# A change to a kernel

A Trainium2 kernel in raw Bass. Each change is traced through the code before it is run; then its result is given, and at the end why.

## The inputs

From the reference program:

~~~python
D_MODEL = 1024
BATCH = 1
SEQ = 256
DEPTH = 2
DEC_BATCH = 8
DEC_SEQ = 1
PAST_LEN = 256
PAGE_SIZE = 128
N_HEADS = 8
N_KV_HEADS = 2
HEAD_DIM = 64
GROUP = N_HEADS // N_KV_HEADS
Q_W = N_HEADS * HEAD_DIM
KV_W = N_KV_HEADS * HEAD_DIM
CMP_BLOCK = 32
CMP_STRIDE = 16
CMP_HIDDEN = 128
SEL_BLOCK = 64
N_SEL = 8
WINDOW = 512
Q_BLOCK = 128
ROPE_THETA = 10000.0
SSM_WIDTH = D_MODEL // 2
SSM_GROUP = 16
SSM_GROUPS = SSM_WIDTH // SSM_GROUP
SSM_STATE = 64
SSM_CHUNK = 128
D_FF = 11 * D_MODEL // 4
CONV_W = 3
PLE_DIM = 256
EPS = 1e-6
NEG_INF = -1e30
FORCE_SCORE = 1e9
SCALE = HEAD_DIM ** -0.5
SPLIT_SIZES = (Q_W, KV_W, KV_W, KV_W, KV_W, KV_W, KV_W, 3 * N_HEADS, SSM_WIDTH, D_MODEL, D_MODEL)
N_IN = sum(SPLIT_SIZES)
kernel_name = 'nsa_s5_hybrid_decode_step'
~~~

The reference program's inputs, by name, type and shape:

~~~text
x_prompt: float32 [1, 256, 1024]
x_sample: float32 [8, 1, 1024]
cache_cmp: float32 [2, 20, 128, 2, 2, 64]
cache_sel: float32 [2, 20, 128, 2, 2, 64]
cache_win: float32 [2, 8, 256, 2, 2, 64]
state_ssm_re: float32 [2, 8, 32, 64]
state_ssm_im: float32 [2, 8, 32, 64]
state_conv: float32 [2, 8, 2, 2816]
page_table: int32 [8, 2]
p_prompt: float32 [2, 1, 256, 256]
p_sample: float32 [2, 8, 1, 256]
g_attn: float32 [2, 1024]
w_in: float32 [2, 1024, 3864]
g_q: float32 [2, 64]
g_kc: float32 [2, 64]
g_ks: float32 [2, 64]
g_kw: float32 [2, 64]
cmp_wk1: float32 [2, 32, 64, 128]
cmp_pek: float32 [2, 32, 64]
cmp_wk2: float32 [2, 128, 64]
cmp_wv1: float32 [2, 32, 64, 128]
cmp_pev: float32 [2, 32, 64]
cmp_wv2: float32 [2, 128, 64]
ssm_a_re: float32 [2, 32, 64]
ssm_a_im: float32 [2, 32, 64]
ssm_log_dt: float32 [2, 32]
ssm_b_re: float32 [2, 32, 64, 16]
ssm_b_im: float32 [2, 32, 64, 16]
ssm_c_re: float32 [2, 32, 16, 64]
ssm_c_im: float32 [2, 32, 16, 64]
ssm_d: float32 [2, 32, 16]
w_a: float32 [2, 512, 1024]
w_glu1: float32 [2, 512, 1024]
w_glu2: float32 [2, 512, 1024]
w_o: float32 [2, 1024, 1024]
g_ffn: float32 [2, 1024]
w_up: float32 [2, 1024, 5632]
conv_w: float32 [2, 3, 2816]
conv_b: float32 [2, 2816]
w_down: float32 [2, 2816, 1024]
g_ple: float32 [2, 1024]
w_ple_gate: float32 [2, 1024, 1024]
w_ple: float32 [2, 256, 1024]
~~~

## The kernel

This version passes the check below. Parts that the changes do not touch are left out, as marked.

~~~python
from contextlib import ExitStack
import concourse.bass as bass
from concourse import mybir
F32 = mybir.dt.float32
I32 = mybir.dt.int32
ALU = mybir.AluOpType
ACT = mybir.ActivationFunctionType
AX = mybir.AxisListType.X
ds = bass.ds
P = 128
D, DEPTH, SEQ, NB = 1024, 2, 256, 8
NT = SEQ + NB
KD = D // P
H, KV, HD = 8, 2, 64
QW, KVW = H * HD, KV * HD
# ... lines 16 to 19 left out
ST = NG * NS_ // P
NQ = ST // 2
HALF = SEQ // 2
UW = HALF + NB
FF = 2816
KF = FF // P
PLE = 256
QKV = QW + 6 * KVW + 3 * H
U0, GA0 = QKV, QKV + SSMW
EPS = 1e-6
SCALE = HD ** -0.5
NEG = -1e30
NSEQ = NB + 1
KEYS = 2 * (PAST + 1) + NCMP
NEW0, CMP0 = 2 * PAST, 2 * PAST + 2
XR = 2 * NSEQ + 1
INV2PI = 0.15915494309189535
CONSTS, EARLY = 9, 7
ROUND = 12582912.0
PI2_A, PI2_B, PI2_C = 6.28125, 0.0019350051879882812, 3.0199157663446332e-07
SLOT = 2240
SLOTS = 5
QW_CHUNKS = [(256 * i, 256) for i in range(4)] + [(1024, 280)]
GATES_AT = ((8, 14), (5, 8))
U_AT = 2
B_AT = (2, None)
SUM_AT = (0, 0)
LAG = (3, 1)
STEPS_AT = ((3, 5, 6, 7, 8, 9, 10, 12), (3, 4, 5, 6, 7, 8, 9, 10))
# ... lines 49 to 61 stand in the diff
SQUARES_AT = ((13, 13), (12, 13))
PLAIN_UP = 2
PAIRS = KD // 2
HT = NT // 2
ACT_PRO, DVE_PRO = 4, 6
BANKS, ACT_BANKS = 3, 4
def offsets(stages):
    at, out = 0, {}
    for name, n in stages:
        out[name] = at
        at += n
    return out, at
def act_stages(L):
    own, coming = L == 0, L + 1 < DEPTH
    return offsets((
        ("qkv", 3 * len(QW_CHUNKS) + 2 * NB + 4 + 4 * own + 2 * len(GATES_AT[L])), ("pe", 1), ("states", 1),
        ("gates_rotary", 2), ("turn_qk", 9), ("cmp", 1), ("hidden", 2),
        ("v_cmp", 3), ("glu_softmax", 2), ("s_probs", 2), ("glu_out", 2), ("p_cmp", 1), ("s_out", 1), ("p_probs", 2 * H + len(GATES_IN_HEADS) + 2 * len(GLU_IN_HEADS)), ("glu", KD - EARLY_GLU), ("conv", 1),
        ("ple_in", 2), ("up", PLAIN_UP), ("gate_rows", 1), ("next_b", 4 * coming), ("ple", KD), ("ple_gate", KD if coming else 3)))
def dve_stages(L):
# ... lines 82 to 88 stand in the diff
V_AT, V_SIZE = zip(*(dve_stages(L) for L in range(DEPTH)))
A_BASE = [ACT_PRO + sum(A_SIZE[:L]) for L in range(DEPTH + 1)]
V_BASE = [DVE_PRO + sum(V_SIZE[:L]) for L in range(DEPTH + 1)]
def act_jobs(L, stage, n=0):
    return A_BASE[L] + A_AT[L][stage] + n
def dve_jobs(L, stage, n=0):
    return V_BASE[L] + V_AT[L][stage] + n
def c_taken(L):
    return dve_jobs(0, "c", 2) if L == 0 else dve_jobs(L - 1, "down", 3 * 3 + 3)
def params_taken(L):
    return 6 if L == 0 else dve_jobs(L - 1, "down", 3 + 1)
def direct_taken(L):
    return dve_jobs(0, "k0", 1) if L == 0 else dve_jobs(L - 1, "direct", 1)
JOBS = 3 * len(QW_CHUNKS)
def qkv_jobs(L, j):
    return min(j + 1, JOBS) + max(0, j + 1 - LAG[L]) + 4 * (j >= U_AT) + 4 * (L == 0 and j >= B_AT[0]) + sum(2 - (g == 14) for g in GATES_AT[L] if g <= j) + (14 in GATES_AT[L] and j >= 16)
def caches_turned(L, s):
    j = 2 * s + 1 + LAG[L]
    return act_jobs(L, "qkv", qkv_jobs(L, j - 1) + (j < JOBS) + 1)
def up_bank(L, f, b):
    return dve_jobs(L, "up", PLAIN_UP + 3 * (f - PLAIN_UP) + b + 1)
def down_bank(L, i, b):
    return dve_jobs(L, "down", 3 * i + b + 1 + ((i > 0) + 2 * (i > 2)) * (L + 1 < DEPTH))
def shared(L, c):
    return L + 1 < DEPTH and c >= SHARED_FROM
def sums_made(L, c):
    return c - SHARED_FROM + 1 if shared(L, c) else L * SHARED_FROM + c + 1
def h_after_out(L, k):
    return L * (KD - OUT_PAIRS) + (k // 2 + 1 if k < 2 * OUT_PAIRS else k - OUT_PAIRS + 1)
def probs_turned(L, u):
    return act_jobs(L, "p_probs", u + 1 + sum(v <= u for v in GATES_IN_HEADS) + 2 * sum(v <= u for v in GLU_IN_HEADS))
def weight_chunks(L):
    names = []
    for i in range(5):
        names += [("qkv", i)]
        if i == U_AT // 3:
            names += [("u", j) for j in range(2)]
        if 3 * i + 2 in GATES_AT[L]:
# ... lines 127 to 133 stand in the diff
    names += [("w_o", i) for i in range(4)]
    names += [("up", i) for i in range(22)]
    names += [("down", i) for i in range(DOWN_CHUNKS)]
    names += [("ple", i) for i in range(2)]
    names += [("ple_gate", i) for i in range(4)]
    return names
V_LOADS = 16 * (NB * PAGES + 2)
CHUNKS = [weight_chunks(L) for L in range(DEPTH)]
NCH = len(CHUNKS[0])
UP_AT = [CHUNKS[L].index(("up", 0)) for L in range(DEPTH)]
GATE_AT = CHUNKS[DEPTH - 1].index(("ple_gate", 0))
OUT_AT = [CHUNKS[L].index(("w_o", 0)) for L in range(DEPTH)]
DOWN_AT = [CHUNKS[L].index(("down", 0)) for L in range(DEPTH)]
BLOCK_GATE_AT = [[CHUNKS[L].index(("gate", i)) for i in BLOCK_GATES] for L in range(DEPTH)]
SUMMED = 1 + KF - PLAIN_UP
def trunk(nc, A, C, O):
    ctx = ExitStack()
    with ctx:
        def sb(name, shape, dt=F32):
            return ctx.enter_context(nc.sbuf_tensor(name, shape, dt))
        def sem(name):
            return ctx.enter_context(nc.semaphore(name))
        ring = sb("ring", [P, SLOTS, SLOT])
        hT = sb("hT", [P, KD, NT])
        xn = sb("xn", [P, KD, NT])
        z = sb("z", [P, 3, QKV])
        vpast = sb("vpast", [P, 2, NB, PAGES, KVW])
        R1 = sb("R1", [P, KF * NT])
        kall = sb("kall", [P, NB * KEYS])
        sg = sb("sg", [P, 2, KD, NT])
# ... lines 164 to 166 left out
        PT = sb("PT", [P, 2, 2, 2, SEQ])
        pcwf = sb("pcw", [P, 8 * UW])
# ... lines 169 to 231 left out
        HH = pcwf[:].rearrange("p (b i c t) -> p b i c t", b=2, i=2, c=2)
# ... lines 233 to 249 left out
        sgf = sg[:].rearrange("p g k t -> p (g k t)")
        XS = sgf[:, 0:4 * PAIRS * HT].rearrange("p (j k t) -> p j k t", j=4, k=PAIRS)
        XT2 = sgf[:, 2112:2112 + 4 * PAIRS * HT].rearrange("p (j k t) -> p j k t", j=4, k=PAIRS)
        hg2 = [(aT[:, k, :] if k < 4 else CL[:].rearrange("p r k c -> p (r k c)")[:, NT * (k - 4):NT * (k - 3)] if k < 7 else
                CT[:].rearrange("p r k c -> p (r k c)")[:, 0:NT]) for k in range(KD)]
        bpads = [x[:, 0:2048].rearrange("p (r i e g c) -> p r i e g c", r=2, i=ST, e=2, g=2) for x in (sgf, vpf)]
        bw = [x[:, 256 * j:256 * j + 256].rearrange("p (i c) -> p i c", i=ST) for x in (W1f, W2f, Gf) for j in range(2)]
        BT = sgf[:, 2112:4160].rearrange("p (r q n) -> p r q n", r=2, q=NQ)
        bst = sgf[:, 2112:2624].rearrange("p (r i c) -> p r i c", r=2, i=ST)
        cst_c = sgf[:, 2624:3136].rearrange("p (r k s) -> p r k s", r=2, k=4)
        cpad = sgf[:, 3136:4160].rearrange("p (r k g s) -> p r k g s", r=2, k=4, g=2)
        p_rows = kall[:, FF:FF + 3 * PLE].rearrange("p (t k) -> p t k", t=3)
        pT = kall[:, FF + 3 * PLE:FF + 3 * PLE + 2 * NT].rearrange("p (k t) -> p k t", k=2)
        plT = sg[:, 0]
        z_sq = (sgf[:, 2112:3008], sgf[:, 3008:3904], aT[:].rearrange("p k t -> p (k t)")[:, 0:896])
        rope = sgf[:, 2640:4176]
        qT = aT[:, :, 0:SEQ]
        hgT = [(uT, aT)[j // 4][:, j % 4, :] for j in range(KD)]
        def unit(u):
            return u // 4, u // 2 % 2, u % 2
        turned = (PT[:], vpf[:, 0:8 * SEQ].rearrange("p (g b k q) -> p g b k q", g=KV, b=2, k=2))
        def S(u):
            at, nk = (0, SEQ, 2 * SEQ, 4 * SEQ)[u % 4], P * (unit(u)[1] + 1)
            return Sf[:, at:at + 2 * nk].rearrange("p (b k) -> p b k", b=2)
        ang = Sf[:, 0:24 * ST].rearrange("p (w k i) -> p w k i", w=3, k=8)
        hg = Sf[:, 0:4 * NSEQ * NCMP].rearrange("p (v n) -> p v n", v=2)
        PTf = PT[:].rearrange("p a b c q -> p (a b c q)")
        kst = PTf[:, 0:1024].rearrange("p (b v g k) -> p b v g k", b=2, v=2, g=PAGES)
        cst = PTf[:, 1024:2048].rearrange("p (b x) -> p b x", b=2)
        SS = R1[:, 3072:3072 + KEYS]
        PTs = R1[:, 0:7 * P + 32]
        o_rows = R1[:, 960:1216]
        SPf = R1[:, 1216:1728]
        early_tanh = R1[:, 1856:1856 + 2 * NT].rearrange("p (b t) -> p b t", b=2)
        early_glu = R1[:, 1856 + 2 * NT:1856 + 4 * NT].rearrange("p (b t) -> p b t", b=2)
        SP_ = SPf.rearrange("p (h n) -> p h n", h=16)[:, :, 0:NCMP]
        pcmp = pcwf[:, 0:512]
        vprompt = R1[:, 1728:1856]
        vcmp = R1[0:NCMP, 4320:5472].rearrange("p (s k) -> p s k", s=NSEQ)
# ... lines 289 to 295 stand in the diff
        pair_corner, pair_first = PTf[:, 1584:1584 + HT], PTf[:, 1716:1716 + HT]
        tg = PTf[:, 0:2 * NT].rearrange("p (b t) -> p b t", b=2)
        cv = PTf[:, 2 * NT:4 * NT].rearrange("p (b t) -> p b t", b=2)
        gcol = PTf[:, 4 * NT:4 * NT + 10 * KF].rearrange("p (t f) -> p t f", f=KF)
        cvT = PTf[:, 4 * NT + 10 * KF:4 * NT + 30 * KF].rearrange("p (t f) -> p t f", f=KF)
        ident = c_id[:]
        bankA = [ctx.enter_context(nc.psum_tensor(f"bank_act{i}", [P, 512], F32)) for i in range(ACT_BANKS)]
        banksV = ctx.enter_context(nc.psum_tensor("bank_dve", [P, BANKS, 512], F32))
        bankV = [banksV[:, i, :] for i in range(BANKS)]
        bankO = ctx.enter_context(nc.psum_tensor("bank_o", [P, 512], F32))
        consts_in, early_in = sem("consts_in"), sem("early_in")
        x_in, x1_in, x2_in, ident_in = sem("x_in"), sem("x1_in"), sem("x2_in"), sem("ident_in")
        hg_ready, rr_ready = sem("hg_ready"), sem("rr_ready")
        weights_in = [sem(f"weights_in{i}") for i in range(SLOTS)]
        weights_used = sem("weights_used")
        act_ready, act_freed = sem("act_ready"), sem("act_freed")
        dve_ready, dve_freed = sem("dve_ready"), sem("dve_freed")
        dve_step, pool_step = sem("dve_step"), sem("pool_step")
        params_in, more_in = sem("params_in"), sem("more_in")
        g_in = sem("g_in")
        smat_in = sem("smat_in")
        h0_in = sem("h0_in")
        k_in = [sem("k_in0"), sem("k_in1")]
        kw_in = [sem("kw_in0"), sem("kw_in1")]
        v_in = sem("v_in")
        cmp_in = [sem("cmp_in0"), sem("cmp_in1")]
        rows_out, cmp_out = sem("rows_out"), sem("cmp_out")
# ... lines 323 to 351 left out
        first_copied, halves_ready, old_ready = sem("first_copied"), sem("halves_ready"), sem("old_ready")
# ... lines 353 to 362 left out
        pair_made, pair_tanh = sem("pair_made"), sem("pair_tanh")
        b_diff_ready, b_sum_ready = sem("b_diff_ready"), sem("b_sum_ready")
# ... lines 365 to 383 left out
        def down_sums(c):
            n = DOWN_PARTS[c % 3][1] // 2
            flat = vpf[:, 0:4 * P * n] if c == 0 else (zf, sgf)[c % 2][:, 0:4 * P * n]
            return flat.rearrange("p (j k n) -> p j k n", j=4, k=n)
        def act_sums(p):
            flat, at = (kall, 512 + 396 * p) if p < 5 else (zf, 2100 + 396 * (p - 5)) if p < 9 else (pcwf, 396 * (p - 9))
# ... lines 390 to 396 left out
        def _(sp):
# ... lines 398 to 426 left out
            for L in range(DEPTH):
                for m, (name, i) in enumerate(CHUNKS[L]):
# ... lines 429 to 461 left out
                    elif name == "gate":
                        put(KD, 256, 0, 256, cols("w_in", 0, KD, GA0 + 256 * i, 256)(L))
                    elif name == "w_a":
                        for g in range(KV):
                            w = A["w_a"].rearrange("l (g c d) n -> d (l g) c n", g=KV, c=4)
                            put(4, 512, 0, 512, w[:, ds(L * KV + g, 1), :, 512 * i:512 * i + 512]
                                .rearrange("d a c n -> d (a c) n"), slice(64 * g, 64 * g + 64))
                    elif name == "glu":
                        put(4, 256, 0, 512, cols("w_glu1", 0, 4, 256 * i, 256)(L))
                        put(4, 256, 256, 512, cols("w_glu2", 0, 4, 256 * i, 256)(L))
                    elif name == "w_o":
                        put(KD, 256, 0, 256, cols("w_o", 0, KD, 256 * i, 256)(L))
# ... lines 474 to 491 left out
            for c0, c1, freed, count in ((0, 512, dve_freed, dve_jobs(DEPTH - 1, "result", 2)), (512, 768, act_freed, A_BASE[DEPTH] + 1),
# ... lines 493 to 495 left out
        def dmas_of(name):
            return 2 if name in ("cmp", "w_a", "glu", "up") else 1
# ... lines 498 to 500 left out
        def _(pool):
            def await_(what, count):
                pool.wait_ge(what, count)
            with nc.allow_non_contiguous_dma(reason="short rows"):
# ... lines 505 to 525 left out
                for L in range(DEPTH):
# ... lines 527 to 614 left out
                    for i in range(OUT_PAIRS):
# ... lines 616 to 670 left out
        def _(pe):
            def run(L, program, base_a, base_v):
# ... lines 673 to 680 left out
                def dve_bank():
                    n = n_v[0]
                    n_v[0] += 1
                    if n >= BANKS or base_v is not None:
                        count = (base_v if base_v is not None else 0) + (n - BANKS + 1 if n >= BANKS else 0)
                        pe.wait_ge(dve_freed, count)
                    return bankV[n % BANKS]
# ... lines 688 to 762 left out
            def layer(L, act_bank, dve_bank, next_chunk, mm):
# ... lines 764 to 800 left out
                n_drive = [V_AT[L]["drive"]]
                def drive(q):
                    if q == 0:
                        pe.wait_ge(act_freed, act_jobs(L, "qkv", qkv_jobs(L, B_AT[0] if L == 0 else U_AT)))
                    at = n_drive[0] % BANKS, (n_drive[0] + 1) % BANKS
# ... lines 806 to 808 left out
                    banks = [bankV[i] for i in sorted(at)]
# ... lines 810 to 861 left out
                def block_gates_direct(i, bank):
                    next_chunk()
                    w = block_gate_weights(L, i)
                    product(bank[:, 0:HT], w[1, 1], x_quarter(xn, 1, 1))
                    product(bank[:, HT:2 * HT], w[1, 2], x_quarter(xn, 2, 1))
                def block_gates_rest(i, bank):
                    w, done = block_gate_weights(L, i), L * len(BLOCK_GATES) + i + 1
                    pe.wait_ge(xb_sums_ready, L + 1)
                    pe.wait_ge(b_second_ready, done)
                    product(bank[:, 2 * HT:3 * HT], GS[1], XB[1]).then_inc(dve_ready, 1)
                    bank = dve_bank()
                    pe.wait_ge(b_sum_ready, done)
                    product(bank[:, 0:HT], GS[0], XB[0])
                    pe.wait_ge(b_diff_ready, done)
                    product(bank[:, HT:2 * HT], GS[2], XB[2]).then_inc(dve_ready, 1)
                    bank = dve_bank()
                    pe.wait_ge(b_fourth_ready, done)
                    product(bank[:, 0:HT], GS[3], x_quarter(xn, 2, 2))
                    product(bank[:, HT:2 * HT], w[2, 2], XB[3]).then_inc(dve_ready, 1)
                for jobs in range(2 * NB + LAG[L]):
# ... lines 882 to 922 left out
                    if jobs in STEPS_AT[L]:
                        drive(STEPS_AT[L].index(jobs))
# ... lines 925 to 950 left out
                    last.then_inc(act_ready, 1)
                    if t < 2:
                        gates(2)
                if L == 0:
                    pe.wait_ge(consts_in, 16 * CONSTS)
                pe.wait_ge(gates_ready, L + 1)
                pe.matmul(dve_bank()[:, 0:24], c_sel[:], bg[0:NB, 2, :], start=True, stop=True).then_inc(dve_ready, 1)
                bank = act_bank()
                for t in range(2):
                    for w in range(4):
                        for a in range(2):
                            c = w * P + t * HD
                            last = pe.matmul(bank[HD * a:HD * a + HD, c:c + HD], z[:, t, QW + HD * w:QW + HD * w + HD], ident[:, a:P:2],
                                             start=True, stop=True)
                last.then_inc(act_ready, 1)
                bank_pair = dve_bank()
                block_gates_direct(0, bank_pair)
                block_gates_rest(0, bank_pair)
                pe.wait_ge(act_freed, act_jobs(L, "cmp", 1))
                for v in range(2):
                    if v == 1:
                        bank_pair = dve_bank()
                        block_gates_direct(1, bank_pair)
                        block_gates_rest(1, bank_pair)
                    w = next_chunk()[:, 0:16 * P].rearrange("p (j f) -> p j f", j=16)
                    bank = act_bank()
# ... lines 977 to 982 stand in the diff
                n = NSEQ * NCMP
                for r in range(2):
                    for g in range(KV):
                        last = pe.matmul(bank[64 * g:64 * g + 64, 256 * r:256 * r + n], w2[:, r, :], hg[:, 0, n * g:n * g + n],
                                         start=True, stop=True)
                last.then_inc(dve_ready, 1)
                pe.wait_ge(act_freed, act_jobs(L, "hidden", 2))
                for j in range(3):
                    bank = act_bank()
                    for i in range(3 if j < 2 else 2):
                        for g in range(KV):
                            c = (g * NSEQ + 3 * j + i) * NCMP
                            last = pe.matmul(bank[0:NCMP, (2 * i + g) * HD:(2 * i + g + 1) * HD], hg[:, 1, c:c + NCMP], w2[:, 2, :],
                                             start=True, stop=True)
                    for i in range(4 if j == 2 else 0):
                        for g in range(KV):
                            c = NSEQ * KV * NCMP + (g * NSEQ + NB) * NCMP
                            last = pe.matmul(bank[32 * i:32 * i + 32, 256 + HD * g:256 + HD * g + HD], Sf[:, c:c + 32], w2[:, 2, :],
                                             start=True, stop=True)
                    last.then_inc(act_ready, 1)
                pe.wait_ge(kcmp_ready, L + 1)
                for c0, n in ((0, 2 * PAST), (NEW0, KEYS - NEW0)):
                    bank = dve_bank()
                    for odd in range(2):
                        for j in range(4):
                            s = 2 * j + odd
# ... lines 1009 to 1100 left out
                for u in range(2 * H):
                    if u in GATES_IN_HEADS:
                        gates(1)
                    if u in GLU_IN_HEADS:
                        early_glu_tile(GLU_BEFORE + GLU_IN_HEADS.index(u))
                    turn_probs(u)
                    if u % 2 == 0 and u + 5 < 2 * H:
# ... lines 1108 to 1111 left out
                head_out(H // 2 - 1)
# ... lines 1113 to 1121 left out
                for o in range(EARLY_GLU, KD):
# ... lines 1123 to 1136 left out
                for i in range(OUT_PAIRS):
                    next_chunk()
                    w, s = out_weights(L, i), WS[:, i % 2]
                    done = L * OUT_PAIRS + i + 1
# ... lines 1141 to 1155 left out
                for i in range(KD // 2 - OUT_PAIRS):
# ... lines 1157 to 1331 left out
        def _(act_):
            n = [0]
            def fn(out, in_, func=ACT.Copy, **kw):
                return act_.activation(out, in_, func, **kw)
# ... lines 1336 to 1377 left out
            def std(L, i):
                if i < 2:
                    fn(warm[:], c_bias[:, 1:2], ACT.Sqrt)
                act_.wait_ge(dve_ready, dve_jobs(L, f"norm{i}", 1))
                bank = bankV[V_AT[L][f"norm{i}"] % BANKS]
# ... lines 1383 to 1389 left out
            for L in range(DEPTH):
# ... lines 1391 to 1500 left out
                        if jobs == SQUARES_AT[L][t]:
                            z_squares(t)
                    if jobs == ROOT_AT[L]:
                        act_.wait_ge(hvar_ready, L + 1)
                        fn(ss[:, 0:2, :], ss[:, 0:2, :], ACT.Sqrt)
                        fn(ss[0:NB, 2, :], ss[0:NB, 2, :], ACT.Sqrt).then_inc(hstd_ready, 1)
                bank = take(base)
                for v in range(2):
                    last = fn(XT[:, v, :, 2 * NSEQ, :].rearrange("p j (r n) -> p r n j", n=2),
                              bank[:, 16 * v:16 * v + 16].rearrange("p (n j) -> p n j", j=8).unsqueeze(1).broadcast_to([P, 8, 2, 8]))
                last.then_inc(act_freed, 1)
                act_.wait_ge(act_freed, act_jobs(L, "pe", 1))
                fn(bg[:, 0:2, :], z[:, 0:2, 1280:QKV], ACT.Tanh, scale=0.5)
                fn(bg[0:NB, 2, :], z[0:NB, 2, 1280:QKV], ACT.Tanh, scale=0.5).then_inc(gates_tanh, 1)
                bank = take(base)
                fn(st_out[:], bank[:, 0:2 * P].rearrange("p (r n) -> p r n", r=2))
                fn(fin_out[:], bank[0:ST, 2 * P:4 * P].rearrange("p (r n) -> p r n", r=2)).then_inc(act_freed, 1)
                gates(2)
                for t in range(2):
                    fn(qT[:, :, P * t:P * t + P], take(base)[:].rearrange("p (c q) -> p c q", c=4)).then_inc(act_freed, 1)
                    fn(kT[:, :, P * t:P * t + P], take(base)[:, 0:2 * P].rearrange("p (b q) -> p b q", b=2)).then_inc(act_freed, 1)
                    gates(2)
                bank = take(base)
                for g in range(KV):
                    own = qpad[64 * g:64 * g + 64, :].rearrange("p (s x) -> p s x", s=NB)
                    fn(own[:, :, 4 * g:4 * g + 4], bank[64 * g:64 * g + 64, 0:4 * NB].rearrange("p (c s) -> p s c", c=4))
# ... lines 1527 to 1534 stand in the diff
                    fn(sg[:, 1, even, :], pair_out[:, 0, :], ACT.Tanh, scale=0.5)
                    fn(sg[:, 1, odd, 0:HT], pair_out[:, 1, HT:NT], ACT.Tanh, scale=0.5)
                    fn(sg[:, 1, odd, HT:NT], pair_corner, ACT.Tanh, scale=0.5).then_inc(pair_tanh, 1)
                def early_glu_out(o):
                    if o >= 2:
                        act_.wait_ge(glu_merged, L * EARLY_GLU + o - 1)
                    fn(early_tanh[:, o % 2, :], take(base)[:, 0:NT], ACT.Tanh, scale=0.5).then_inc(act_freed, 1)
                    fn(early_glu[:, o % 2, :], take(base)[:, 0:NT]).then_inc(act_freed, 1)
                pair_first_copy(0)
                gate_tile[0] += 2 * len(BLOCK_GATES)
                act_.wait_ge(y_taken, L * NQ + NQ + 2)
                for k in range(4):
                    fn(uT[:, k, :], uT[:, k, :], ACT.Gelu_apprx_tanh).then_inc(y_gelu, 1)
                pair_tanhs(0)
                for v in range(2):
                    if v == 1:
                        pair_first_copy(1)
                        pair_tanhs(1)
                    bank = take(base)
# ... lines 1554 to 1559 stand in the diff
                fn(vcmp[:, 6:NB, :], bank[0:NCMP, 0:2 * KVW].rearrange("p (s d) -> p s d", s=2))
                fn(vprompt, bank[:, 2 * KVW:3 * KVW]).then_inc(act_freed, 1)
                act_.wait_ge(s_max, L + 1)
                for b in range(2):
                    fn(SS[:, PAST * b:PAST * b + PAST], SS[:, PAST * b:PAST * b + PAST], ACT.Exp, bias=sq4[:, 4 + b:5 + b],
                       accum_out=sq4[:, 8 + b:9 + b])
                    fn(SS[:, NEW0 + b:NEW0 + b + 1], SS[:, NEW0 + b:NEW0 + b + 1], ACT.Exp, bias=sq4[:, 4 + b:5 + b])
                fn(SS[:, CMP0:KEYS], SS[:, CMP0:KEYS], ACT.Exp, bias=sq4[:, 6:7], accum_out=sq4[:, 10:11]).then_inc(s_exp, 1)
                def exps(u):
                    act_.wait_ge(p_max, L * 2 * H + u + 1)
                    for b in range(2):
                        last = fn(S(u)[:, b], S(u)[:, b], ACT.Exp, bias=mx[:, u % 4, b:b + 1],
                                  accum_out=sums[:, u % 4, b:b + 1])
                    last.then_inc(p_exp, 1)
                exps(0)
                act_.wait_ge(c_arg, L + 1)
                fn(SP_, SP_, ACT.Exp).then_inc(c_exp, 1)
                early_glu_out(0)
                fn(PTs[:, 0:4 * P], take(base)[:]).then_inc(act_freed, 1)
                bank = take(base)
                fn(PTs[0:NCMP, 4 * P:5 * P], bank[0:NCMP, 0:P])
                fn(PTs[0:NB, 5 * P:7 * P], bank[0:NB, P:3 * P]).then_inc(act_freed, 1)
                exps(1)
                early_glu_out(1)
                exps(2)
                act_.wait_ge(o_ready, L * 5 + 1)
                fn(o_rows, bankO[:, 0:2 * P]).then_inc(o_taken, 1)
# ... lines 1587 to 1592 left out
                for u in range(2 * H):
                    if 0 < u < 2 * H - 2:
                        exps(u + 2)
                    if u in GATES_IN_HEADS:
                        gates(1)
                    if u in GLU_IN_HEADS:
                        early_glu_out(GLU_BEFORE + GLU_IN_HEADS.index(u))
# ... lines 1600 to 1607 left out
                for o in range(EARLY_GLU, KD):
                    if o >= EARLY_GLU + 2:
# ... lines 1610 to 1618 left out
                for i in range(OUT_PAIRS):
                    act_.wait_ge(dve_ready, dve_jobs(L, "w_o", 3 * i + 1))
                    fn(first_out, bankV[(V_AT[L]["w_o"] + 3 * i) % BANKS][:, 0:HT]).then_inc(first_copied, 1)
                    squares(L, 1, h_added, lambda k: h_after_out(L, k), (2 * i, 2 * i + 1))
                squares(L, 1, h_added, lambda k: h_after_out(L, k), range(2 * OUT_PAIRS, KD))
# ... lines 1624 to 1643 left out
                for f in range(PLAIN_UP, KF):
                    act_.wait_ge(dve_ready, up_bank(L, f, 0))
                    fn(first_product, bankV[(V_AT[L]["up"] + PLAIN_UP + 3 * (f - PLAIN_UP)) % BANKS][:, 0:HT]).then_inc(first_copied, 1)
# ... lines 1647 to 1652 left out
                for i in range(KD // 2):
                    act_.wait_ge(dve_ready, down_bank(L, i, 0))
                    fn(first_down, bankV[(down_bank(L, i, 0) - 1 - V_BASE[L]) % BANKS][:, 0:HT]).then_inc(first_copied, 1)
# ... lines 1656 to 1668 left out
                if L + 1 == DEPTH:
# ... lines 1670 to 1672 left out
                    for i in range(2):
                        act_.wait_ge(dve_ready, dve_jobs(L, f"gate_pair{i}", 1))
                        fn(first_down, bankV[V_AT[L][f"gate_pair{i}"] % BANKS][:, 0:HT]).then_inc(first_copied, 1)
# ... lines 1676 to 1693 left out
            act_.wait_ge(dve_freed, dve_jobs(DEPTH - 1, "result", 3))
            act_.dma_start(y_sample.rearrange("s a d -> s (a d)"), xrows[0:NB, 2, :]).then_inc(y_out, 16)
        @block.vector
        def _(dve):
            n, step = [0], [0]
            def take(base):
                dve.wait_ge(dve_ready, base + (n[0] + 1))
                n[0] += 1
                return bankV[(n[0] - 1) % BANKS]
# ... lines 1703 to 1720 left out
            def prep_steps(L):
                dve.wait_ge(params_in, L * 128 + 112)
                dve.tensor_copy(ssm_rows[:, 2, :].rearrange("p (g n) -> p g n", g=2),
                                dt_rows[:].unsqueeze(2).broadcast_to([ST, 2, NS_])).then_inc(dt_rows_ready, 1)
# ... lines 1725 to 1797 left out
                link(tt(li, cr, bw_, MUL))
                tt(lr, p0, p1, ADD)
                link(tt(li, p2, li, SUB))
            def prep_direct(L, base):
                skip = W1f[:, 0:256].rearrange("p (q c) -> p q c", q=NQ)
                link(tt(skip, prm2[:, L, 24:32].unsqueeze(2).broadcast_to([P, NQ, 32]), c_eye[:].unsqueeze(1).broadcast_to([P, NQ, 32]), MUL))
                bank = take(base)
                for i in range(2):
                    a = 64 * i
                    last = tt(skip[a:a + 32], bank[a:a + 32, 0:256].rearrange("p (q c) -> p q c", q=NQ), skip[a:a + 32], ADD)
                last.then_inc(dve_freed, 1)
                dve.wait_ge(dve_freed, base + n[0])
                link(tt(KD_.rearrange("p q (j c) -> p q j c", j=4), skip.unsqueeze(2).broadcast_to([P, NQ, 4, 32]),
                        c_qmask[:].unsqueeze(1).unsqueeze(3).broadcast_to([P, NQ, 4, 32]), MUL))
                dve.tensor_copy(h0[:].rearrange("p r x -> p (r x)"), take(base)[:, 0:2 * P]).then_inc(dve_freed, 1)
                dve.wait_ge(dve_freed, base + n[0])
                def over(x):
                    return x.unsqueeze(1).broadcast_to([P, NB, ST])
                w = [[x[:, P * r:P * r + P] for r in range(2)] for x in (W1f, W2f)]
                for r in range(2):
                    for x, a, j in ((w[0][r], abr, r), (w[1][r], abi, 1 - r)):
                        last = tt(x.rearrange("p (s i) -> p s i", s=NB), h0[:, j].rearrange("p (s i) -> p s i", s=NB), over(a), MUL)
                link(last)
                for r in range(2):
                    last = tt(h0[:, r], w[0][r], w[1][r], ADD if r else SUB)
                link(last)
            dve.wait_ge(ident_in, 32)
# ... lines 1825 to 1837 stand in the diff
            prep_angles(0)
            dve.sem_inc(h_done, KD)
            for L in range(DEPTH):
                n[0] = 0
                base = V_BASE[L]
                prm = prm2[:, L]
                def norm(i):
                    take(base)
                    dve.wait_ge(std_ready, L * 3 + i + 1)
                    if i == 0:
                        dve.reciprocal(rr[:, 0:2], rr[:, 0:2])
                        dve.reciprocal(rr[0:NB, 2:3], rr[0:NB, 2:3])
                        dve.reciprocal(rr[64:64 + NB, 2:3], rr[64:64 + NB, 2:3]).then_inc(rr_ready, 1)
                    dve.reciprocal(rstd[:], rstd[:]).then_inc(dve_freed, 1)
                    dve.wait_ge(dve_freed, base + n[0])
                    for k in range(KD):
                        if i < 2:
                            tt(xn[:, k, :], hgT[k], rstd[:], MUL).then_inc(normed, 1)
                        else:
                            stt(xn[:, k, :], hT[:, k, :], prm[:, KD * i + k:KD * i + k + 1], rstd[:], MUL, MUL).then_inc(normed, 1)
                norm(0)
                if L == 0:
                    dve.wait_ge(early_in, 16 * EARLY)
                if L == 0:
                    prep_products(0)
                    prep_pads(0)
                    prep_drive(0)
# ... lines 1865 to 1868 left out
                for q in range(NQ):
                    dve.wait_ge(rot_ready, L * NQ + q + 1)
                    lo, hi = sorted((n[0] % BANKS, (n[0] + 1) % BANKS))
# ... lines 1872 to 1900 left out
                def parts(t):
                    m = P if t < 2 else NB
                    return m, z[0:m, t, 0:QW].rearrange("p (h d) -> p h d", h=H), \
# ... lines 1904 to 1914 left out
                for t in range(3):
                    m, zq, zk = parts(t)
                    tt(zq, zq, ss[0:m, t, 0:H].unsqueeze(2).broadcast_to([m, H, HD]), MUL)
                    link(tt(zk, zk, ss[0:m, t, H:14].rearrange("p (j g) -> p j g", j=3).unsqueeze(3).broadcast_to([m, 3, KV, HD]), MUL))
                    tt(zq, zq, gains[0:m, 0:1, :].broadcast_to([m, H, HD]), MUL)
                    link(tt(zk, zk, gains[0:m, 1:4, :].unsqueeze(2).broadcast_to([m, 3, KV, HD]), MUL))
                    qc, qs = (rope[0:m, 512 * j:512 * j + 512].rearrange("p (h d) -> p h d", h=H) for j in range(2))
# ... lines 1922 to 1925 left out
                    tt(qc, zq, co.unsqueeze(1).broadcast_to([m, H, HD]), MUL)
                    for a, b in ((0, hf), (hf, 0)):
                        tt(qs[:, :, a:a + hf], zq[:, :, b:b + hf], si[:, a:a + hf].unsqueeze(1).broadcast_to([m, H, hf]), MUL)
# ... lines 1929 to 1939 left out
                def more_pair_sums(i):
                    m = L * NCH + BLOCK_GATE_AT[L][i]
                    done = L * len(BLOCK_GATES) + i + 1
                    w = block_gate_weights(L, i)
                    dve.wait_ge(weights_in[m % SLOTS], slot_count(m))
                    tt(GS[2], w[1, 1], w[2, 1], SUB).then_inc(b_diff_ready, 1)
                    tt(GS[0], w[2, 1], w[2, 2], ADD).then_inc(b_sum_ready, 1)
                    dve.wait_ge(b_diff_ready, done)
                    tt(GS[1], w[2, 2], GS[2], SUB).then_inc(b_second_ready, 1)
                    dve.wait_ge(b_second_ready, done)
                    tt(GS[3], w[1, 2], GS[1], SUB).then_inc(b_fourth_ready, 1)
                def add_pair(i):
                    second = pair_out[:, :, HT:NT]
                    bank = take(base)
                    if i > 0:
                        dve.wait_ge(pair_tanh, L * len(BLOCK_GATES) + i)
                    dve.wait_ge(first_copied, L * FIRSTS + i + 1)
                    tt(pair_out[:, :, 0:HT], pair_first.unsqueeze(1).broadcast_to([P, 2, HT]), bank[:, HT:3 * HT].rearrange("p (r t) -> p r t", r=2), ADD).then_inc(dve_freed, 1)
                    dve.wait_ge(dve_freed, base + n[0])
                    bank = take(base)
                    link(tt(second, pair_out[:, 1:2, 0:HT].broadcast_to([P, 2, HT]), bank[:, 0:2 * HT].rearrange("p (r t) -> p r t", r=2), ADD))
                    tt(pair_corner, pair_out[:, 1, HT:NT], bank[:, 0:HT], ADD).then_inc(dve_freed, 1)
                    dve.wait_ge(dve_freed, base + n[0])
                    bank = take(base)
                    tt(second, second, bank[:, 0:2 * HT].rearrange("p (r t) -> p r t", r=2), ADD).then_inc(dve_freed, 1)
                    dve.wait_ge(dve_freed, base + n[0])
                    dve.sem_inc(pair_made, 1)
                x = {(j, q): x_quarter(xn, j, q) for j in (1, 2) for q in (1, 2)}
                dve.wait_ge(y_taken, L * NQ + NQ + 2)
                dve.wait_ge(act_freed, act_jobs(L, "pe", 1))
                dve.wait_ge(roped, L * 3 + 3)
                tt(XB[2], x[2, 2], x[1, 2], SUB)
                link(tt(XB[0], x[1, 2], x[1, 1], SUB))
                link(tt(XB[1], x[2, 2], XB[0], SUB))
                tt(XB[3], x[2, 1], XB[1], SUB).then_inc(xb_sums_ready, 1)
                more_pair_sums(0)
                bank = take(base)
                tt(g64[:], bank[:, 0:24].rearrange("p (h b) -> p h b", h=H), c_head[:].unsqueeze(2).broadcast_to([P, H, 3]), MUL).then_inc(dve_freed, 1)
                dve.wait_ge(dve_freed, base + n[0])
                link(dve.tensor_reduce(gg[:], g64[:].rearrange("p h b -> p b h"), AX, ADD))
# ... lines 1980 to 1985 stand in the diff
                              table[:].unsqueeze(1).broadcast_to([P, NSEQ, NCMP]), MUL)
                last.then_inc(dve_freed, 1)
                dve.wait_ge(dve_freed, base + n[0])
                kv_ = kct.rearrange("p r (s n) -> p r s n", s=NSEQ)
                tt(keys[:, :, CMP0:KEYS], kv_[:, 0, 0:NB], kv_[:, 1, 0:NB], ADD)
                tt(kcmp[:], kv_[:, 0, NB], kv_[:, 1, NB], ADD).then_inc(kcmp_ready, 1)
                ts(SS[:, 0:NEW0], take(base)[:], SCALE, None, MUL).then_inc(dve_freed, 1)
                ts(SS[:, NEW0:KEYS], take(base)[:, 0:KEYS - NEW0], SCALE, None, MUL).then_inc(dve_freed, 1)
                dve.wait_ge(dve_freed, base + n[0])
                dve.tensor_reduce(sq4[:, 0:2], SS[:, 0:NEW0].rearrange("p (b k) -> p b k", b=2), AX, MAX)
                link(dve.tensor_reduce(sq4[:, 2:3], SS[:, CMP0:KEYS], AX, MAX))
                link(tt(sq4[:, 0:2], sq4[:, 0:2], SS[:, NEW0:CMP0], MAX))
                ts(sq4[:, 4:7], sq4[:, 0:3], -1.0, None, MUL).then_inc(s_max, 1)
                def scores(u):
                    t = unit(u)[1]
                    nk = P * (t + 1)
                    bank = take(base)
                    if u >= 4:
                        dve.wait_ge(act_ready, probs_turned(L, u - 4))
                    stt(S(u), bank[:, 0:2 * nk].rearrange("p (b k) -> p b k", b=2), SCALE,
                        c_mask[:, SEQ - nk:SEQ].unsqueeze(1).broadcast_to([P, 2, nk]), MUL, ADD).then_inc(dve_freed, 1)
                    dve.wait_ge(dve_freed, base + n[0])
                    dve.tensor_reduce(mx[:, u % 4, 0:2], S(u), AX, MAX, negate=True).then_inc(p_max, 1)
                scores(0)
                sc = SPf.rearrange("p (t h n) -> p t h n", t=2, h=H)[:, :, :, 0:NCMP]
                for g in range(KV):
                    bt = take(base)[:, 0:8 * NCMP].rearrange("p (t c n) -> p t c n", t=2, c=4)
                    for t in range(2):
                        last = stt(sc[:, t, g:H:2], bt[:, t], SCALE,
# ... lines 2015 to 2019 left out
                def weigh(u):
# ... lines 2021 to 2023 left out
                    dve.wait_ge(p_exp, L * 2 * H + u + 1)
# ... lines 2025 to 2043 left out
                for t in range(2):
                    last = tt(sc[:, t], sc[:, t], c_cmask[:, 1, t, :].unsqueeze(1).broadcast_to([P, H, NCMP]), MUL)
# ... lines 2046 to 2054 left out
                def merge_glu(o):
                    if o < GLU_BEFORE:
                        dve.wait_ge(act_freed, act_jobs(L, ("glu_softmax", "glu_out")[o], 2))
                    else:
                        dve.wait_ge(act_freed, probs_turned(L, GLU_IN_HEADS[o - GLU_BEFORE]) - 1)
                    link(stt(early_glu[:, o % 2, :], early_tanh[:, o % 2, :], 1.0, early_glu[:, o % 2, :], ADD, MUL))
                    stt(sg[:, 1, o, :], sg[:, 1, o, :], 1.0, early_glu[:, o % 2, :], ADD, MUL).then_inc(glu_merged, 1)
                for u in range(2 * H):
                    if u + 2 < 2 * H:
# ... lines 2064 to 2067 left out
                    if u - 1 in GLU_IN_HEADS:
                        merge_glu(GLU_BEFORE + GLU_IN_HEADS.index(u - 1))
                if 2 * H - 1 in GLU_IN_HEADS:
                    merge_glu(EARLY_GLU - 1)
# ... lines 2072 to 2077 left out
                def more_out_sums(i):
                    m = L * NCH + OUT_AT[L] + i
                    done = L * OUT_PAIRS + i + 1
# ... lines 2081 to 2086 left out
                def merge(o):
                    if o < EARLY_GLU:
                        dve.wait_ge(glu_merged, L * EARLY_GLU + o + 1)
                        stt(sg[:, 0, o, :], sg[:, 1, o, :], 0.5, sg[:, 0, o, :], MUL, ADD).then_inc(merged, 1)
                    else:
                        bank = take(base)
                        dve.wait_ge(act_freed, act_jobs(L, "glu", o - EARLY_GLU + 1))
# ... lines 2094 to 2102 left out
                for o in range(KD):
# ... lines 2104 to 2107 left out
                    if 0 < o <= EARLY_GLU:
# ... lines 2109 to 2111 left out
                for o in range(min(EARLY_GLU, KD - 1), KD):
                    merge(o)
                for i in range(OUT_PAIRS):
                    if i + 1 < OUT_PAIRS:
# ... lines 2116 to 2118 left out
                    dve.wait_ge(first_copied, L * FIRSTS + len(BLOCK_GATES) + i + 1)
# ... lines 2120 to 2137 left out
                for o in range(2 * OUT_PAIRS, KD):
# ... lines 2139 to 2142 left out
                    if o == 2 * OUT_PAIRS:
# ... lines 2144 to 2211 left out
                for f in range(PLAIN_UP, KF):
# ... lines 2213 to 2215 left out
                    dve.wait_ge(first_copied, L * FIRSTS + len(BLOCK_GATES) + OUT_PAIRS + f - PLAIN_UP + 1)
# ... lines 2217 to 2236 left out
                for c in range(DOWN_CHUNKS):
                    if c + 1 < DOWN_CHUNKS:
                        more_down_sums(c + 1)
                    if L + 1 < DEPTH:
                        if c == 2:
                            prep_steps(L + 1)
# ... lines 2243 to 2254 left out
                    if c % 3 == 2:
# ... lines 2256 to 2258 left out
                        dve.wait_ge(first_copied, L * FIRSTS + len(BLOCK_GATES) + OUT_PAIRS + KF - PLAIN_UP + i + 1)
# ... lines 2260 to 2292 left out
                def gate_pair(i):
                    both, second = down_out, down_out[:, :, HT:NT]
                    bank = take(base)
                    dve.wait_ge(first_copied, (L + 1) * FIRSTS + i + 1)
# ... lines 2297 to 2404 left out
~~~

## The check

Each version is built for the chip and then run in the instruction-level simulator with its race detector on. The run must end, and the outputs must be finite and agree with the reference within bounds. A version can fail by a data race, a semaphore race, a deadlock, NaN or inf, wrong values, a read of memory that it has not written, or a refusal by the build. The simulator fills memory that was never written with NaN and refuses most reads of bytes that still belong to an earlier tile.

## Change 1, to the kernel above

~~~diff
--- before.py
+++ after.py
@@ -49,13 +49,13 @@
 OUTPUTS_AT = ((6, 7, 8, 9, 10, 12, 13, 14), (5, 6, 7, 8, 9, 10, 11, 12))
 SHARED_FROM = 12
 OUT_PAIRS = 3
-BLOCK_GATES = (5, 6)
+BLOCK_GATES = (5, 6, 7)
 FIRSTS = len(BLOCK_GATES) + OUT_PAIRS + 20 + KD // 2
 DOWN_PARTS = ((0, 8), (8, 8), (16, 6))
 DOWN_CHUNKS = 12
 PAGES_AT = ({8: (2,), 9: (3,), 11: (4, 5), 12: (6, 7)}, {8: (2, 3), 9: (4,), 11: (5, 6), 12: (7,)})
-GATES_IN_HEADS = (1, 3)
-GLU_IN_HEADS = (5, 7, 9, 11, 13, 15)
+GATES_IN_HEADS = ()
+GLU_IN_HEADS = (1, 3, 7, 9, 13, 15)
 GLU_BEFORE = 2
 EARLY_GLU = GLU_BEFORE + len(GLU_IN_HEADS)
 ROOT_AT = (15, 15)
@@ -82,7 +82,7 @@
     own, coming = L == 0, L + 1 < DEPTH
     return offsets((
         ("norm0", 1), ("c", 2 * own), ("k0", own), ("h0", own),
-        ("drive", ST), ("s_gates", 1), ("gates_a", 3), ("gates_b", 3), ("k_cmp", 1), ("s_scores", 2), ("c_scores", 2), ("p_scores", 2 * H), ("w_a", KD), ("glu", KD - EARLY_GLU), ("w_o", 3 * OUT_PAIRS + KD - 2 * OUT_PAIRS),
+        ("drive", ST), ("s_gates", 1), ("gates_a", 3), ("gates_b", 3), ("gates_c", 3), ("k_cmp", 1), ("s_scores", 2), ("c_scores", 2), ("p_scores", 2 * H), ("w_a", KD), ("glu", KD - EARLY_GLU), ("w_o", 3 * OUT_PAIRS + KD - 2 * OUT_PAIRS),
         ("norm1", 1), ("up", PLAIN_UP + 3 * (KF - PLAIN_UP)), ("down", 3 * KD // 2 + 3 * coming), ("norm2", 1), ("direct", 2 * coming),
         ("gate_raw", not coming), ("gate_pair0", 3 * (not coming)), ("gate_pair1", 3 * (not coming)), ("result", 3 * (not coming))))
 A_AT, A_SIZE = zip(*(act_stages(L) for L in range(DEPTH)))
@@ -127,7 +127,7 @@
             names += [("gate", GATES_AT[L].index(3 * i + 2))]
     names += [("gate", i) for i in range(len(GATES_AT[L]), 5)]
     names += [("gate", 5), ("cmp", 0), ("gate", 6), ("cmp", 1)]
-    names += [("glu", 0), ("gate", 7)]
+    names += [("gate", 7), ("glu", 0)]
     names += [("glu", i) for i in range(1, EARLY_GLU // 2)]
     names += [("w_a", i) for i in range(2)]
     names += [("glu", i) for i in range(EARLY_GLU // 2, 4)]
@@ -289,7 +289,7 @@
         kct = R1[:, 5472:5742].rearrange("p (r n) -> p r n", r=2)
         st_out = h0_rows
         fin_out = ssm_rows[:, 0:2, :]
-        XB = [sgf[:, 3168 + 528 * j:3696 + 528 * j] if j < 2 else PTf[:, 528 * (j - 2):528 * (j - 1)] for j in range(4)]
+        XB = [pcwf[:, 528:1056], sgf[:, 3696:4224], PTf[:, 0:528], PTf[:, 528:1056]]
         XB = [x.rearrange("p (k t) -> p k t", k=PAIRS) for x in XB]
         GS = [(CL, CT)[j // 2][:].rearrange("p r k c -> p (r k c)")[:, 512 * (j % 2):512 * (j % 2) + 512].rearrange("p (k n) -> p k n", k=PAIRS) for j in range(4)]
         pair_out = PTf[:, 1056:1056 + 2 * NT].rearrange("p (r t) -> p r t", r=2)
@@ -977,6 +977,9 @@
                     for j in range(16):
                         last = mm(bank[:, 0:XR * NCMP], w[:, j, :], XT[:, v, j % 8, :, j // 8:j // 8 + NCMP], j, 16)
                     last.then_inc(act_ready, 1)
+                bank_pair = dve_bank()
+                block_gates_direct(2, bank_pair)
+                block_gates_rest(2, bank_pair)
                 pe.wait_ge(act_freed, act_jobs(L, "hidden", 1))
                 bank = dve_bank()
                 pe.wait_ge(more_in, L * 128 + 128)
@@ -1527,8 +1530,8 @@
                 fn(keys[:, :, NEW0:NEW0 + 2], bank[:, 4 * NB:6 * NB].rearrange("p (b s) -> p s b", b=2)).then_inc(act_freed, 1)
                 pairs(take(base), NB).then_inc(act_freed, 1)
                 def pair_first_copy(i):
-                    act_.wait_ge(dve_ready, dve_jobs(L, ("gates_a", "gates_b")[i], 1))
-                    fn(pair_first, bankV[V_AT[L][("gates_a", "gates_b")[i]] % BANKS][:, 0:HT]).then_inc(first_copied, 1)
+                    act_.wait_ge(dve_ready, dve_jobs(L, ("gates_a", "gates_b", "gates_c")[i], 1))
+                    fn(pair_first, bankV[V_AT[L][("gates_a", "gates_b", "gates_c")[i]] % BANKS][:, 0:HT]).then_inc(first_copied, 1)
                 def pair_tanhs(i):
                     act_.wait_ge(pair_made, L * len(BLOCK_GATES) + i + 1)
                     even, odd = 2 * BLOCK_GATES[i] - KD, 2 * BLOCK_GATES[i] + 1 - KD
@@ -1554,6 +1557,8 @@
                     fn(pe_col[:, v:v + 1], bank[:, 2 * NSEQ * NCMP:2 * NSEQ * NCMP + 1]).then_inc(pe_bias, 1)
                     act_.wait_ge(pe_bias, L * 2 + v + 1)
                     fn(hg[:, v, :], bank[:, 0:2 * NSEQ * NCMP], ACT.Gelu_apprx_tanh, bias=pe_col[:, v:v + 1]).then_inc(act_freed, 1)
+                pair_first_copy(2)
+                pair_tanhs(2)
                 for j in range(2):
                     fn(vcmp[:, 3 * j:3 * j + 3, :], take(base)[0:NCMP, 0:3 * KVW].rearrange("p (s d) -> p s d", s=3)).then_inc(act_freed, 1)
                 bank = take(base)
@@ -1825,13 +1830,14 @@
             dve.tensor_copy(prm2[:, 0, 0:KD], take(0)[:, 0:KD]).then_inc(dve_freed, 1)
             dve.wait_ge(dve_freed, 1)
             for k in range(1, KD, 2):
+                if k == KD - 1:
+                    prep_steps(0)
                 bank = take(0)
                 dve.tensor_copy(hT[:, k, :], bank[:, 0:NT])
                 ts(hgT[k], bank[:, 0:NT], prm2[:, 0, k:k + 1], None, MUL).then_inc(dve_freed, 1)
                 dve.wait_ge(act_freed, (k + 1) // 2)
                 dve.wait_ge(dve_freed, n[0])
                 dve.sem_inc(hg_ready, 2)
-            prep_steps(0)
             prep_params(0, 0)
             for k in range(KD):
                 add_squares(0, 0, k)
@@ -1980,6 +1986,8 @@
                 add_pair(0)
                 more_pair_sums(1)
                 add_pair(1)
+                more_pair_sums(2)
+                add_pair(2)
                 bank = take(base)
                 for r, table in ((0, c_ccos), (1, c_csin)):
                     last = tt(kct[:, r].rearrange("p (s n) -> p s n", s=NSEQ), bank[:, 256 * r:256 * r + NSEQ * NCMP].rearrange("p (s n) -> p s n", s=NSEQ),
~~~

### Trace

1. The hunks in order.
 - Constants: `BLOCK_GATES` gains 7, `GATES_IN_HEADS` becomes empty, and the glu heads move to 1, 3, 7, 9, 13, 15.
 - `dve_stages` gains `("gates_c", 3)`.
 - `weight_chunks` puts `("gate", 7)` before `("glu", 0)`.
 - `XB[0]` moves from `sgf[:, 3168:3696]` to `pcwf[:, 528:1056]`. The other three keep their columns.
 - PE: a third `block_gates_direct`/`block_gates_rest` follows the cmp loop, on three `bankV` banks.
 - ACT: the name tuple grows, and `pair_first_copy(2)` and `pair_tanhs(2)` follow the hidden loop.
 - DVE prologue: `prep_steps(0)` moves before the k = 7 trip.
 - DVE: `more_pair_sums(2)` and `add_pair(2)` are added before k_cmp.

2. Do the weight chunks match PE's consumption? The list is gate 5, cmp 0, gate 6, cmp 1, gate 7, glu 0. PE calls `next_chunk()` in `block_gates_direct(0)`, cmp v=0, direct(1), cmp v=1, direct(2). The orders agree. In the heads, glu tiles o = 2..7 run at 1, 3, 7, 9, 13, 15, which are three pairs for chunks 1, 2, 3. `EARLY_GLU` stays 2+6 = 8, so glu 1..3 still precede w_a. The chunk count is unchanged. `BLOCK_GATE_AT` looks up gate 7 by name.

3. Do the DVE job counts match? PE takes one `dve_bank()` before direct(2) and two inside rest(2), with three increments of `dve_ready`. DVE takes three banks in `add_pair(2)` and increments `dve_freed` three times. Both sit after gates_b and before k_cmp, as the stage tuple says. ACT reads bank `V_AT["gates_c"] % 3`, the same running index. `drive` and everything earlier keep their offsets, and later names go through `offsets`.

4. Do the ACT counts match? `p_probs` was 16+2+12 = 30 and is now 16+0+12 = 28, since two `gates(1)` jobs vanish on PE and ACT together. `gate_tile[0] += 2 * len(BLOCK_GATES)` adds 6 where 4 plus two later tiles stood. `probs_turned(0)` is 1; `probs_turned(1)` is 2+0+2 = 4; its minus-one form, 3, covers both early glu copies at head 1. The pair copies use `first_copied` and `pair_tanh`, not `act_freed`.

5. Do the per-layer semaphores hold? `FIRSTS` is 3+3+20+4 = 30. `add_pair(2)` waits `first_copied` at 3 in layer 0 and 33 in layer 1; the w_o and up waits use `len(BLOCK_GATES)`, so in layer 0 they start at 4 and 7. `b_*_ready` and `pair_made` reach 3 and 6 with base `L * len(BLOCK_GATES)`. `xb_sums_ready` is still one per layer.

6. Are the shared scratch buffers safe on the third round? `more_pair_sums(2)` overwrites `GS` after `add_pair(1)`, whose three takes waited for PE's gates_b products, the last readers. `add_pair(2)` overwrites `pair_out` after waiting `pair_tanh` at 2, that is after `pair_tanhs(1)`. `pair_first_copy(2)` overwrites `pair_first` after ACT passed `pair_made` at 2. All three are closed by waits.

7. Which tanh output lands on a live operand? `sg[:, 1]` starts at column 2112 with 264 per tile. Gate 6 writes tiles 4, 5: 3168..3696, which was the old `XB[0]`. That would have been destroyed before gates_c, but `XB[0]` has moved. Gate 7 writes tiles 6, 7: 3696..4224, exactly `XB[1]`. `pair_tanhs(2)` waits `pair_made` at 3, after DVE took all gates_c banks, so PE has finished with `XB[1]`.

8. Is `pcwf[:, 528:1056]` free? UW is 128+8 = 136, so `pcwf` has 1088 columns and the slice fits. `HH` covers all of it as two buffers of 544. DVE writes `XB[0]` after `y_taken` reaches `L * NQ + NQ + 2`, the layer's last y, so PE's output reads of HH are over. Eight q steps share two HH buffers, so no long-lived state can rest there. The copying-out of the final state for q = 7 is in left-out lines; nothing printed shows it unordered. `pcmp` is columns 0..512, disjoint, and `act_sums` uses pcwf much later. `link` orders `XB[0]` before `XB[1]` reads it, and the final `xb_sums_ready` increment follows on DVE, with that link already completed.

9. Could PT be written too early, since `XB[2]`, `XB[3]` and `pair_out` live longer? Printed ACT code reaches the head loop only after `pair_tanhs(2)`, which follows PE's last read. The left-out loads into PT are not visible.

10. Is there a cycle of waits? PE issues gates_c before waiting for `hidden`, but needs only DVE's freed banks. DVE's gates_c needs ACT's `first_copied`, which follows hidden v=1; that needs cmp 1, already issued, and `pair_tanhs(1)` before it, whose `pair_made` comes from `add_pair(1)`, ahead of gates_c on DVE. PE's v_cmp then comes after ACT's `pair_tanhs(2)`. No loop is found. The gate 7 load needs its slot freed by a chunk five earlier, already consumed.

11. Early glu at heads 1 and 3: ACT for o=2 waits `glu_merged` at 1, and o=3 waits 2. The calls `merge_glu(0)` and `merge_glu(1)` are not printed. If both come by u=2, DVE needs only `probs_turned(0)` = 1 and exps(2), both ahead of the ACT stall at head 1, so the count is met. A much later placement would be a concern, but no printed line shows one. `merge_glu(6)` and `merge_glu(7)` need tanh tiles 6 and 7, which ACT wrote before the heads; the Trainium skill states that ScalarE's queue is strict FIFO, and the `act_freed` counts come from later ACT instructions.

12. Does moving `prep_steps(0)` stall? Its printed lines wait `params_in` at 112 and copy to `ssm_rows`, signalling `dt_rows_ready`; no take is printed. Only trip k = 7 is delayed behind a load. PE's and ACT's earlier trips need nothing from it. The bank counter is untouched.

13. Operands: the new products, copies and subtractions are the same SBUF and PSUM forms, 128 partitions, with 132-wide pieces giving 396 columns in one bank. All are legal.

14. Forecast: the riskiest new access is the write of `XB[0]` into pcwf over HH, closed by the `y_taken` wait as far as the printed lines go; the earlier glu heads come second. No fault is established, so a pass is the likely result.

Verdict before the run: it passes the check (chance of passing: 78 in 100).

### Result

The version passed the check.

## Why change 1 passed

A near version failed with a data race:

~~~text
RaceCondition: Single-core race (core 0)
READ(sg) without proper synchronization with prior op WRITE(sg) which is Activation instruction #254, but this READ is only synchronized with Activation instructions through #253.
Prior Instruction I-8287 : ACT Activation wait:S[pair_made]>=2 out=[dt.float32@sg_set+3168:[[4224, 128], [1, 264]]] in=[dt.float32@PT_set+1056:[[2048, 128], [1, 264]], 0, 0.5, 0] func=ActivationFunctionType.Tanh 
[cut]
~~~

From that version to this one:

~~~diff
--- before.py
+++ after.py
@@ -290,5 +290,5 @@
         st_out = h0_rows
         fin_out = ssm_rows[:, 0:2, :]
-        XB = [sgf[:, 3168 + 528 * j:3696 + 528 * j] if j < 2 else PTf[:, 528 * (j - 2):528 * (j - 1)] for j in range(4)]
+        XB = [pcwf[:, 528:1056], sgf[:, 3696:4224], PTf[:, 0:528], PTf[:, 528:1056]]
         XB = [x.rearrange("p (k t) -> p k t", k=PAIRS) for x in XB]
         GS = [(CL, CT)[j // 2][:].rearrange("p r k c -> p (r k c)")[:, 512 * (j % 2):512 * (j % 2) + 512].rearrange("p (k n) -> p k n", k=PAIRS) for j in range(4)]
~~~

The easiest break was the third gate pair reading `XB[0]` after the ScalarE tanh of pair 1 had been written.

For gate 6, `even` is 2·6 − 8 = 4, so `sg[:, 1, even, :]` begins at column 2112 + 4·264 = 3168. The pair fills 3168 to 3696, exactly the old `XB[0]`. The added `block_gates_rest(2, bank_pair)` still executes `product(bank[:, 0:HT], GS[0], XB[0])`.

In the near version the message names the write `sg_set+3168`, 264 columns, waiting on `pair_made>=2`: `pair_tanhs(1)` in layer 0. The unsynchronized READ is only said to touch sg; the one line that differs moves `XB[0]` alone, and in that layer the only printed read of it after that tanh is that product. The message supplies the race. The code supplies a further point: making the product wait for the tanh would not help, since tanh values would replace the operand.

`XB = [pcwf[:, 528:1056], ...` removes the overlap. The slice fits in 8·136 = 1088 columns, and DVE writes it after `dve.wait_ge(y_taken, L * NQ + NQ + 2)`.

`XB[1]` may stay at 3696 to 4224, where pair 2's tanh lands. `pair_tanhs(2)` waits on `pair_made`, raised only after `add_pair(2)` has taken all three banks. With two pairs, before the change, no product of the same layer read `XB[0]` after gate 6's tanh.

On a chip. No chip run of this version is shown, and a pass in the simulator leaves that open.

The trace in hindsight. The forecast was right, and step 7 decided it: the old `XB[0]` "would have been destroyed before gates_c", which the near version's race bears out at column 3168.

Step 10 is false twice. PE's gates_c "needs only DVE's freed banks": it also waits on `xb_sums_ready` and the four `b_*_ready` semaphores, all raised by DVE. "PE's v_cmp then comes after ACT's `pair_tanhs(2)`": PE waits on `act_jobs(L, "hidden", 2)`, and the pair copy and tanhs raise no `act_freed`, so no printed wait gives that order.

Steps 4, 8, 9 and 11 lean on left-out lines: `gate_tile`, the HH final-state copy, the PT loads and the first two `merge_glu` calls. The pass settles these for the simulator.

To carry over. When a loop over shared operands gains another trip, compute the columns that each earlier trip's results occupy and check that no operand the new trip still reads lies there; where a computed result lands on another instruction's operand, put it behind a wait or an explicit drain that covers the last reader.
